# A change to a kernel

A Trainium2 kernel in raw Bass. Each change is traced through the code before it is run; then its result is given, and at the end why.

## The inputs

From the reference program:

~~~python
D_MODEL = 1024
BATCH = 1
SEQ = 256
DEPTH = 2
GRID_W = 64
CTX_LEN = 256
N_HEADS = 8
N_KV_HEADS = 2
HEAD_DIM = 64
GROUP = N_HEADS // N_KV_HEADS
WINDOW = 128
BLOCK = 128
ROPE_BASE = 10000.0
ROPE_FREQS = HEAD_DIM // 4
CONF_W = 256
CONF_K = 31
SC_W = 256
SC_K = 3
FN_W = 256
FN_GROUPS = 4
FN_GROUP_W = FN_W // FN_GROUPS
N_BRANCH = 4
Q_W = N_HEADS * HEAD_DIM
KV_W = N_KV_HEADS * HEAD_DIM
IN_SIZES = (Q_W, KV_W, KV_W, 2 * CONF_W, SC_W, SC_W, SC_W, FN_W, N_BRANCH * D_MODEL)
IN_W = Q_W + 2 * KV_W + 2 * CONF_W + 3 * SC_W + FN_W + N_BRANCH * D_MODEL
D_FF = 2816
FFN_K = 3
EPS = 1e-6
NEG_INF = -1e30
kernel_name = "hybrid_parallel_mixer_dit_block"
_drawn_inputs = setup_inputs
def setup_inputs(seed: int = 0) -> dict:
    key = jax.random.key(seed)
    ks = jax.random.split(key, 25)
    D = D_MODEL
    def nrm(k, shape, s):
        return jax.random.normal(k, shape, jnp.float32) * s
    return {
        "x": nrm(ks[0], (BATCH, SEQ, D), 1.0),
        "c": nrm(ks[1], (BATCH, D), 1.0),
        "ctx": nrm(ks[2], (BATCH, CTX_LEN, D), 1.0),
        "c_ctx": nrm(ks[3], (D,), 1.0),
        "w_ada": nrm(ks[4], (DEPTH, D, 6 * D), 0.5 * D ** -0.5),
        "b_ada": nrm(ks[5], (DEPTH, 6 * D), 0.02),
        "g_mix": 1.0 + nrm(ks[6], (DEPTH, D), 0.02),
        "w_in": nrm(ks[7], (DEPTH, D, IN_W), D ** -0.5),
        "attn_sink": nrm(ks[8], (DEPTH, N_HEADS), 1.0),
        "conf_dw_w": nrm(ks[9], (DEPTH, CONF_K, CONF_W), CONF_K ** -0.5),
        "conf_dw_b": nrm(ks[10], (DEPTH, CONF_W), 0.02),
        "conf_ln_g": 1.0 + nrm(ks[11], (DEPTH, CONF_W), 0.02),
        "conf_ln_b": nrm(ks[12], (DEPTH, CONF_W), 0.02),
        "sc_w": nrm(ks[13], (DEPTH, SC_K, SC_W), SC_K ** -0.5),
        "w_br_attn": nrm(ks[14], (DEPTH, Q_W, D), Q_W ** -0.5),
        "w_br_conf": nrm(ks[15], (DEPTH, CONF_W, D), CONF_W ** -0.5),
        "w_br_sconv": nrm(ks[16], (DEPTH, SC_W, D), SC_W ** -0.5),
        "w_br_fourier": nrm(ks[17], (DEPTH, FN_W, D), FN_W ** -0.5),
        "w_out": nrm(ks[18], (DEPTH, D, D), D ** -0.5),
        "g_ffn": 1.0 + nrm(ks[19], (DEPTH, D), 0.02),
        "w_up": nrm(ks[20], (DEPTH, D, 2 * D_FF), D ** -0.5),
        "ffn_dw_w": nrm(ks[21], (DEPTH, FFN_K, D_FF), FFN_K ** -0.5),
        "ffn_dw_b": nrm(ks[22], (DEPTH, D_FF), 0.02),
        "w_down": nrm(ks[23], (DEPTH, D_FF, D), D_FF ** -0.5),
        "g_final": 1.0 + nrm(ks[24], (D,), 0.02),
    }
def setup_inputs(seed=0):
    import zlib
    import numpy as np
    out = dict(_drawn_inputs(seed))
    spreads = {}
    factors = {'ctx': 3.307,
     'g_mix': 4.827,
     'attn_sink': 8.0,
     'conf_dw_b': 64.0,
     'conf_ln_g': 200.0,
     'conf_ln_b': 200.0,
     'g_ffn': 20.199,
     'ffn_dw_b': 29.533,
     'g_final': 23.077}
    for name, (base, spread) in spreads.items():
        noise = np.random.default_rng([zlib.crc32(name.encode()), seed]).standard_normal(out[name].shape)
        drawn = base * np.exp(spread * noise) if base else spread * noise
        out[name] = __import__('jax').numpy.asarray(drawn.astype(out[name].dtype))
    for name, factor in factors.items():
        out[name] = (out[name] * factor).astype(out[name].dtype)
    return out
~~~

## The kernel

This version passes the check below. Parts that the changes do not touch are left out, as marked.

~~~python
from contextlib import ExitStack
import concourse.bass as bass
from concourse import mybir
F32 = mybir.dt.float32
F32R = mybir.dt.float32r
BF16 = mybir.dt.bfloat16
ALU = mybir.AluOpType
ACT = mybir.ActivationFunctionType
AX = mybir.AxisListType
P = 128
D = 1024
DEPTH = 2
SEQ = 256
CTX = 256
KD = D // P
N_HEADS = 8
HEAD = 64
Q_W, KV_W = 512, 128
# ... lines 19 to 24 left out
NT = SEQ + CTX
PAD = (CONF_K - 1) // 2
SLOTS = 4
# ... lines 28 to 35 left out
for _name, _count, _tiles in PHASES:
    START[_name] = len(SIZE)
    LEN[_name] = _count
    SIZE += [_tiles] * _count
PER_LAYER = len(SIZE)
# ... lines 41 to 45 left out
FIRST_SLOTS = 6
FIRST_LEAD = AHEAD + 1
FIRST_LAG = [0, 0, 1, 2]
LAST_LATE, LAST_LAG = ("dn0", "dn1"), 3
POS = {_g: _p for _p, _g in enumerate(ORDER)}
REDUCE = {START["in"] + 16 if _g == 2 else ADA_START[_g] + 10 + (4 <= _g < 8) + (_g == 5): _g for _g in ADA_START}
# ... lines 52 to 58 stand in the diff
    if _n - AHEAD in ADA_AT:
        FILLS.append(("ada", ADA_AT[_n - AHEAD]))
PLACE = {_f: _p for _p, _f in enumerate(FILLS)}
def ada_vectors(a):
    return 2 if a < ADA_L or a % ADA_L < 16 else 1
ADA_STEPS, _s = {}, 0
# ... lines 65 to 69 left out
VEC, _at = {}, 0
for _name, _n in [("cc", 2 * KD), ("b_ada", DEPTH * ADA_L), ("g_mix", DEPTH * KD), ("g_ffn", DEPTH * KD),
                  ("g_final", KD), ("sink", DEPTH * N_HEADS), ("conf_w", DEPTH * TAPS), ("conf_b", DEPTH * 2),
                  ("ln_g", DEPTH * 2), ("ln_b", DEPTH * 2), ("sc_w", DEPTH * 2 * SC_K),
                  ("ffn_w", DEPTH * 2 * HALF_FF * 3), ("ffn_b", DEPTH * 2 * HALF_FF), ("eps", 1), ("one", 1)]:
    VEC[_name] = _at
# ... lines 76 to 82 stand in the diff
NMAT = _at
SQUARED = {1: 0, 2: 8, 3: 16, 4: 23}
SUMMED = {1: 0, 2: 7, 3: 14, 4: 20}
MEAN_IN, SPREAD_IN = 5, 10
def normed(r, s):
    return (2 * r if r < 4 else 7) + s + 1
class Step:
    def __init__(self, n, idx, i=None):
        self.n, self.idx, self.i = n, idx, i
# ... lines 92 to 98 left out
def walk(eng, layer, name, step, lead=0, skip=0, keep=0):
# ... lines 100 to 105 left out
    for idx in range(lead, min(skip * SLOTS, count)):
# ... lines 107 to 112 left out
    for idx in range(max(lead, groups * SLOTS), count):
        step(Step(first + idx, idx))
def program(nc, io):
    ctx = ExitStack()
    with ctx:
# ... lines 118 to 134 left out
        X = place("X", [KD, NT])
# ... lines 136 to 146 left out
        k_all = place("k", [NT])
        v = place("v", [NT // P, KV_W])
# ... lines 149 to 154 left out
        sqa = place("sqa", [NT])
        mat = place("mat", [NMAT])
# ... lines 157 to 161 left out
        nsink = place("nsink", [DEPTH * N_HEADS])
# ... lines 163 to 173 left out
        hid_lo = at("hid_lo", [HALF_FF, NT], F32R, y_off + 4 * HALF_FF * NT)
        x_in = at("x_in", [KD, NT], F32, q_off)
        ada_first = at("ada_first", [FIRST_SLOTS, KD, 2 * P], F32, y_off)
        assert y_off + 4 * FIRST_SLOTS * KD * 2 * P <= q_off + 4 * 5 * NT
        pc = at("pc", [2, NT], F32, y_off + 4 * 16 * NT)
# ... lines 179 to 184 stand in the diff
        assert 4 * NT * 4 <= 4 * 2 * KD * P
        x_g = at("x_g", [KD, SEQ], F32, h_off)
        y_out = at("y_out", [2, D], F32, h_off + 4 * KD * NT)
        psA = [ctx.enter_context(nc.psum_tensor(f"psA{b}", [P, 512], F32)) for b in range(4)]
        psB = [ctx.enter_context(nc.psum_tensor(f"psB{b}", [P, 512], F32)) for b in range(4)]
        def reduce_bank(n):
            if n < START["fn"]:
                return psB[0]
            return psB[n % 2 + (2 if START["cf"] <= n < START["out"] else 0)]
        spread_bank = [psB[3], psB[0]]
        out_bank = psB[2]
        last_bank = [psB[2], psB[1]]
        row_bank = [psB[1], psB[2], psB[3], psA[0]]
        def gate_bank(layer, n):
            return psA[2 * layer + n % 2]
        def mix_bank(layer, n):
            return psB[1] if layer and n % 2 else psB[3]
        def turn_bank(layer, half):
            return psB[0 if layer else half]
# ... lines 204 to 207 left out
        def sem(name):
            return ctx.enter_context(nc.semaphore(name))
        raw_full = [sem(f"raw_full{s}") for s in range(SLOTS)]
        first_in = [sem(f"first_in{c}") for c in range(KD)]
        first_mm, first_row, first_turn, first_mod, wide_zero = map(sem, (
            "first_mm", "first_row", "first_turn", "first_mod", "wide_zero"))
        first_sq, first_sum = sem("first_sq"), sem("first_sum")
        mats_late = sem("mats_late")
        x_full = [sem(f"x_full{j}") for j in range(4)]
        mats_in, vecs_in, x_again, stored = map(sem, ("mats_in", "vecs_in", "x_again", "stored"))
        band_in, band_done, gated = map(sem, ("band_in", "band_done", "gated"))
        head_done, rest_done = sem("head_done"), sem("rest_done")
        chunk_done = sem("chunk_done")
        evac = sem("evac")
        ada_acc, reduced = sem("ada_acc"), sem("ada_reduced")
        folded, v_mm, v_done, spread, sq_last, half_done, x_half = map(sem, (
            "folded", "v_mm", "v_done", "spread", "sq_last", "half_done", "x_half"))
        tap_pool = sem("tap_pool")
# ... lines 226 to 233 stand in the diff
        tap, ln_mean, ln_xc, ln_sq, ln_var, ln_root, ln_inv, ln_n, ln_silu, ln_head, ln_rest = map(sem, (
            "tap", "ln_mean", "ln_xc", "ln_sq", "ln_var", "ln_root", "ln_inv", "ln_n", "ln_silu", "ln_head",
            "ln_rest"))
        m_sum, m_head, m_rest = map(sem, ("m_sum", "m_head", "m_rest"))
        cv, silu, hid_head, hid_rest, fin = map(sem, ("cv", "silu", "hid_head", "hid_rest", "fin"))
        fin_act, x_scaled, x_scaled_last, rows = map(sem, ("fin_act", "x_scaled", "x_scaled_last", "rows"))
        def M(name, n=128, off=0):
            return mat[:, MAT[name] + off:MAT[name] + off + n]
# ... lines 242 to 245 left out
        def streams(layer):
            return 2 if layer == 0 else 1
# ... lines 248 to 261 left out
        def batches(layer):
            return [(s, qi, t) for qi in range(2) for t in range(4) for s in range(streams(layer))]
# ... lines 264 to 280 left out
        def _(sp):
            sp.dma_start(vec[:, :], io["vec"]).then_inc(vecs_in, 16)
            def slot_free(p, shift=0):
                if p >= SLOTS:
                    item, m = FILLS[p - SLOTS]
                    if item == "w":
                        sp.wait_ge(rest_done, m + 1 + shift)
                    else:
                        sp.wait_ge(ada_acc, ADA_STEPS[m])
            def load_ada(a):
                p = PLACE[("ada", a)]
                slot_free(p)
# ... lines 293 to 299 stand in the diff
                if c >= FIRST_SLOTS:
# ... lines 301 to 307 stand in the diff
                    src = io[f"w_{name}{layer}"]
                    def load(st):
                        if st.n < FIRST_LEAD:
                            return
                        p = PLACE[("w", st.n)]
                        slot_free(p, 0 if st.i is None else SLOTS * st.i)
                        dst = raw[:, p % SLOTS, 0:tiles * P]
                        if st.i is None:
                            sp.dma_start(dst, src[st.idx]).then_inc(raw_full[p % SLOTS], 16)
                            if st.n - AHEAD in ADA_AT:
                                load_ada(ADA_AT[st.n - AHEAD])
                        else:
                            sp.dma_start(dst, src[bass.ds(st.up(st.idx), 1)].rearrange("a p n -> p (a n)"))\
                                .then_inc(raw_full[p % SLOTS], 16)
                    walk(sp, layer, name, load, skip=LEN[name] if layer == 0 or name == "in" else 0)
                    if layer == 0 and name == "cf":
                        sp.wait_ge(chunk_done, START["fn"] + 1)
                        sp.wait_ge(tap, CONF_K)
                        sp.wait_ge(tap_pool, POOL_STEPS)
                        sp.wait_ge(o_mm, NB[0])
                        sp.wait_ge(evac, START["at"] + LEN["at"])
                        sp.dma_start(x_in[:, :, :], io["x"]).then_inc(x_again, 16)
            for piece in range(4):
                side, t = divmod(piece, 2)
                sp.wait_ge((fin, fin_act)[t], side + 1)
                sp.dma_start(io["out"][t, :, 512 * side:512 * side + 512], y_out[:, t, 512 * side:512 * side + 512])\
                    .then_inc(stored, 16)
            sp.wait_ge(stored, 16 * 4)
        @block.gpsimd
        def _(pool):
            pool.memset(csil_wide[:, :, :], 0.0).then_inc(wide_zero, 1)
            pool.memset(glu[:, :, :, :], 0.0).then_inc(pads, 1)
            pool.wait_ge(first_mm, KD)
            pool.memset(cx[:, :, :, :], 0.0).then_inc(pads, 1)
            for layer in range(DEPTH):
                if layer:
                    pool.wait_ge(chunk_done, PER_LAYER)
                    pool.memset(cx[:, :, :, :], 0.0).then_inc(pads, 1)
                    pool.memset(glu[:, :, :, :], 0.0).then_inc(pads, 1)
                S = streams(layer)
                T = SEQ * S
                n0 = layer * PER_LAYER
                part = both(sqb[:, 0:T], T)
                s0 = 12 * layer
                pool.wait_ge(evac, n0 + 12)
                for c in range(2):
                    w = 3 * (2 * layer + c)
                    u = both(pc[:, c, 0:T], T)
                    for step in range(6):
# ... lines 357 to 359 left out
                        if step == 5:
                            op = pool.tensor_tensor(u, u, both(pb(layer, c), T), ALU.mult)
                        elif step in (0, 1, 3):
                            op = pool.tensor_scalar(part if step else u, cx[:, c, 0:S, tap3:tap3 + SEQ],
                                                    V("sc_w", w + tap3), 0.0, ALU.mult, ALU.add)
                        else:
                            op = pool.tensor_tensor(u, u, part, ALU.add)
                        op.then_inc(sc_step, 1)
                dst = both(acc[:, 1, 0:T], T)
                c0 = POOL_STEPS * layer
                pool.wait_ge(sc_step, s0 + 12)
                pool.wait_ge(evac, n0 + LEN["in"])
                for j in range(CONF_K):
                    w = V("conf_w", TAPS * layer + CONF_K + j)
                    src = glu[:, 1, 0:S, j:j + SEQ]
                    if j == 0:
                        pool.tensor_scalar(dst, src, w, V("conf_b", 2 * layer + 1), ALU.mult, ALU.add)\
# ... lines 377 to 379 left out
                    pool.tensor_scalar(part, src, w, 0.0, ALU.mult, ALU.add).then_inc(tap_pool, 1)
                    pool.wait_ge(tap_pool, c0 + 2 * j + 1)
                    pool.tensor_tensor(dst, dst, part, ALU.add).then_inc(tap_pool, 1)
                def add(n, idx, o, src):
                    pool.wait_ge(evac, n + idx + 1)
                    dst = branch_sum(layer, o)
                    pool.tensor_tensor(dst, dst, src[:, 0:T], ALU.add).then_inc(m_sum, 1)
# ... lines 387 to 393 left out
                for f in range(2):
                    p0 = HALF_FF * (2 * layer + f)
                    def hidden_rest(st):
                        if st.idx % 2:
                            pair, b = st.idx // 2, (st.idx // 2) % 2
                            pool.wait_ge(hid_head, st.up(p0 + pair + 1, 2))
                            dst = hid_lo[:, bass.ds(st.up(pair, 2), 1), 0:T].rearrange("p a t -> p (a t)")
                            src = hid_hi[:, bass.ds(st.up(pair, 2), 1), 0:T].rearrange("p a t -> p (a t)")
# ... lines 402 to 409 left out
        def _(pe):
# ... lines 411 to 513 left out
            def mean_square(r, s):
                if s:
                    pe.wait_ge(root, normed(r, 0))
                for last, squares in enumerate((sqa, sqb)):
# ... lines 518 to 521 left out
                    for b in range(2 * s, 2 * s + 2):
                        mm = pe.matmul(psB[0][:, b:b + 1], squares[:, b * P:(b + 1) * P], M("mean")[:, 0:1],
                                       start=(not last and b == 2 * s), stop=bool(last), skip_group_check=True)
                mm.then_inc(stat, 1)
            def spread_inverse(r, s):
                pe.wait_ge(inv, normed(r, s))
                for b in range(2 * s, 2 * s + 2):
                    mm = pe.matmul(spread_bank[s][:, b * P:(b + 1) * P], root_col[:, b:b + 1].to_broadcast([P, P]),
                                   M("ident"), start=True, stop=True)
# ... lines 531 to 534 left out
            pe.wait_ge(mats_in, 16)
            pe.wait_ge(first_sum, KD - 1)
            for b in range(4):
                mm = pe.matmul(psB[0][:, b:b + 1], sqa[:, b * P:(b + 1) * P], M("mean")[:, 0:1], start=True, stop=True)
            mm.then_inc(stat, 2)
            pe.wait_ge(inv, 2)
            for b in range(4):
                mm = pe.matmul(spread_bank[b // 2][:, b * P:(b + 1) * P], root_col[:, b:b + 1].to_broadcast([P, P]),
                               M("ident"), start=True, stop=True)
# ... lines 544 to 559 left out
                        if kk == KD - 1:
                            mm.then_inc(chunk_done, 1)
                    if j == 0 and at_ + 1 < KD:
                        turn_first(at_ + 1)
            for layer in range(DEPTH):
                n0 = layer * PER_LAYER
# ... lines 566 to 572 stand in the diff
                            mm = pe.matmul(psB[tb][:, c * 256:(c + 1) * 256], f_in(layer, c)[:, tb * P:(tb + 1) * P],
                                           M("chan", 256), start=True, stop=True)
                        mm.then_inc(fc_mm, 1)
                def fourier_positions():
                    pe.wait_ge(fc, fc0 + T // P)
                    for s in range(streams(layer)):
                        for c in range(2):
                            out = psB[2 * s + c][:, 0:SEQ]
                            for h in range(2):
                                mid = f_mid(layer, 2 * s + h)
                                for part in range(2):
                                    mm = pe.matmul(out, mid[:, c, part * P:(part + 1) * P],
                                                   M("pos", SEQ, 512 * h + 256 * part),
                                                   start=(h == 0 and part == 0), stop=(h == 1 and part == 1))
                            mm.then_inc(fn_mm, 1)
                if layer:
                    lead(layer, "in", T, KD, h_hi, h_lo, (h_rest, 32 * layer), 2 * layer)
                for idx in range(AHEAD if layer else FIRST_LEAD, LEN["in"]):
                    st = Step(n0 + idx, idx)
                    reduce_in_front(st)
                    begin(st)
                    both_streams = idx in (12, 13)
                    if both_streams:
                        pe.wait_ge(h_rest, 32 * layer + 16)
# ... lines 597 to 614 stand in the diff
                        fourier_positions()
                    if idx == 15:
                        pe.wait_ge(evac, n0 + 14)
                        for b in range(NT // P):
                            mm = pe.transpose(psB[2][:, b * P:(b + 1) * P], tmp[1][:, b * P:(b + 1) * P], M("ident"))
                        mm.then_inc(v_mm, 1)
                un, b0 = batches(layer), B0[layer]
                def scores(k):
# ... lines 623 to 625 left out
                    if k == 0:
                        pe.wait_ge(rope, 15 * (layer + 1))
                        pe.wait_ge(v_done, layer + 1)
                        pe.wait_ge(evac, n0 + 16)
# ... lines 630 to 632 left out
                    for half in range(2):
                        rows = slice(64 * half, 64 * half + 64)
                        mm = pe.matmul(score_bank(layer, half)[:, 0:nk * P], q[rows, t, q0:q0 + P],
                                       k_all[rows, k0 * P:(k0 + nk) * P], start=True, stop=True)
# ... lines 637 to 642 left out
                def turn(k, half):
# ... lines 644 to 648 left out
                    for b in range(wide(layer, k) // P):
                        mm = pe.transpose(turn_bank(layer, half)[:, b * P:(b + 1) * P],
                                          prob2[:, half, b * P:(b + 1) * P], M("ident"))
# ... lines 652 to 673 left out
                def merge(st, hi, lo, tiles, place, mix, wait):
# ... lines 675 to 682 left out
                    for c in range(tiles):
                        mm = product(mix[:, 0:T], st, KD + c, hi[:, c, 0:T], lo[:, c, 0:T],
                                     c == 0, c == tiles - 1)
                    mm.then_inc(chunk_done, 1)
                for idx in range(LEN["fn"]):
                    st = Step(n0 + START["fn"] + idx, idx)
                    pe.wait_ge(sigd, 34 * layer + 2 + max(idx - 1, 0))
                    pe.wait_ge(evac, n0 + LEN["in"] - (2 if idx == 0 else 0))
# ... lines 691 to 801 left out
            def turn_rows(kk, t):
# ... lines 803 to 806 left out
                mm = pe.transpose(row_bank[2 * (kk // 4) + t][:, (kk % 4) * P:(kk % 4 + 1) * P],
                                  x_g[:, kk, t * P:(t + 1) * P], M("ident"))
# ... lines 809 to 812 left out
            final_mean(sqa, False)
# ... lines 814 to 823 left out
        def _(act):
            def head(st, tiles):
# ... lines 826 to 832 left out
                act.activation(w_hi[:, s, 0:tiles * P], raw[:, r, 0:tiles * P], ACT.Copy).then_inc(head_done, 1)
# ... lines 834 to 837 left out
            def square(count, o, T, direct, before):
# ... lines 839 to 842 left out
                src = X[:, o, 0:T] if isinstance(o, int) else X[:, bass.ds(o, 1), 0:T].rearrange("p a t -> p (a t)")
                act.activation((sqa if direct else sqb)[:, 0:T], src, ACT.Square).then_inc(sq_done, 1)
# ... lines 845 to 855 left out
            def norm_root(r, s):
                act.wait_ge(stat, normed(r, s))
                act.activation(root_col[:, 2 * s:2 * s + 2], psB[0][:, 2 * s:2 * s + 2], ACT.Sqrt,
# ... lines 859 to 876 left out
                        if norm_streams(r) > 1 and s == 0 and kk == 5:
                            norm_root(r, 1)
                        shifted_head(layer, which, s, kk)
            def shifted_head(layer, which, s, kk):
                cols = slice(s * SEQ, (s + 1) * SEQ)
# ... lines 882 to 887 stand in the diff
            act.wait_ge(wide_zero, 1)
            act.activation(csil_wide[:, :, 0:2], vec[:, VEC["cc"]:VEC["cc"] + 2 * KD].rearrange("p (k c) -> p k c", c=2),
                           ACT.Silu).then_inc(csil_done, 1)
            square_buf = [sqa, tmp[0], tmp[1], sqb]
            for kk in range(KD):
# ... lines 893 to 900 left out
            act.activation(root_col[:, :], psB[0][:, 0:4], ACT.Sqrt, bias=V("eps", 0)).then_inc(root, 2)
            for ahead in range(2):
                head(Step(ahead - AHEAD, 0), 8)
            for c in range(KD):
# ... lines 905 to 909 left out
                act.activation(ada_sum[:, c % 2, 0:2 * P], psB[1][:, 0:2 * P], ACT.Copy).then_inc(first_row, 1)
                for s in range(2):
                    cols = slice(s * SEQ, (s + 1) * SEQ)
                    act.wait_ge(ht, 2 * c + s + 1)
                    act.activation(h_hi[:, c, cols], tmp[c % 2][:, cols], ACT.Identity,
                                   bias=mod[:, 0, c, s:s + 1]).then_inc(h_head, 1)
            for layer in range(DEPTH):
                n0 = layer * PER_LAYER
                T = SEQ * streams(layer)
                if layer:
                    norm(layer, 0)
                for idx in range(LEN["in"]):
                    st = Step(n0 + idx, idx)
                    if st.n:
# ... lines 924 to 929 stand in the diff
                        act.wait_ge(band_in, 16)
                        act.activation(band[:, 2, :], M("ident"), ACT.Copy).then_inc(band_done, 1)
                        act.activation(band[:, 0:2, :], acc[:, 0, 0:2 * P].rearrange("p (m n) -> p m n", m=2), ACT.Copy)\
                            .then_inc(band_done, 1)
                    if idx == 11:
                        for tb in range(T // P):
                            act.wait_ge(fc_mm, fc0 + tb + 1)
                            act.activation(f_mid(layer, tb), psB[tb][:, :].rearrange("p (c n) -> p c n", c=2),
                                           ACT.Copy).then_inc(fc, 1)
                    if idx == 13:
                        for j in range(2 * streams(layer)):
                            s, c = divmod(j, 2)
                            act.wait_ge(fn_mm, fc0 + j + 1)
                            act.activation(y_hi[:, c, s * SEQ:(s + 1) * SEQ], psB[j][:, 0:SEQ], ACT.Copy)\
                                .then_inc(fn_head, 1)
                    if idx in (14, 16):
                        act.wait_ge(chunk_done, st.n + 1)
                        act.activation(sig[(idx - 14) // 2][:, 0:T], psA[st.slot][:, 0:T], ACT.Sigmoid)\
# ... lines 948 to 951 left out
                def weigh(k, half):
# ... lines 953 to 956 left out
                    act.activation(prob2[:, half, 0:wide(layer, k)], score_bank(layer, half)[:, 0:wide(layer, k)],
                                   ACT.Exp, bias=small[:, b % 2, 1, half:half + 1], scale=HEAD ** -0.5,
# ... lines 959 to 1021 left out
                for idx in range(LEN["at"]):
# ... lines 1023 to 1030 left out
                    if idx == 7:
                        act.wait_ge(ln_var, layer + 1)
                        act.activation(sqb[:, 0:T], psB[0][:, 0:T], ACT.Sqrt, bias=V("eps", 0),
                                       scale=float(D // CONF_W)).then_inc(ln_root, 1)
# ... lines 1035 to 1069 left out
                for f in range(2):
                    p0 = HALF_FF * (2 * layer + f)
                    def hidden_head(n, pair, b):
                        act.wait_ge(evac, n)
                        dst = hid_hi[:, bass.ds(pair, 1), 0:T].rearrange("p a t -> p (a t)")
                        act.activation(dst, sig[b][:, 0:T], ACT.Copy).then_inc(hid_head, 1)
                    def lift(st):
# ... lines 1077 to 1086 left out
                        else:
                            act.wait_ge(evac, st.up(st.n))
                            act.activation(tmp[b][:, 0:T], tmp[b][:, 0:T], ACT.Silu).then_inc(silu, 1)
# ... lines 1090 to 1096 left out
            act.wait_ge(inv, normed(2 * DEPTH, 0))
            for side in range(2):
                act.wait_ge(rows, 2 * side + 2)
# ... lines 1100 to 1102 left out
        def _(dve):
            def rest(st, tiles):
# ... lines 1105 to 1109 left out
                dve.tensor_tensor(w_lo[:, s, 0:tiles * P], raw[:, r, 0:tiles * P],
                                  w_hi[:, s, 0:tiles * P].bitcast(F32), ALU.subtract).then_inc(rest_done, 1)
            def size(st, name):
                return SIZE[START[name]] if st.i is not None else SIZE[(st.n + AHEAD) % PER_LAYER]
            def ada_step(a):
# ... lines 1115 to 1122 left out
                for vv in range(ada_vectors(a)):
                    w, dst, c = raw[:, p % SLOTS, 0:KD * P], ada_sum[:, vv, :], csil[:, kk, vv:vv + 1]
# ... lines 1125 to 1165 left out
            def add_square(count, T):
                r, o = divmod(count, 8)
                if 0 < o < 7:
# ... lines 1169 to 1171 left out
                    dve.tensor_tensor(sqa[:, 0:T], sqa[:, 0:T], sqb[:, 0:T], ALU.add).then_inc(sq_sum, 1)
            def add_stream_square(r, s):
# ... lines 1174 to 1176 left out
                dve.tensor_tensor(sqa[:, cols], sqa[:, cols], sqb[:, cols], ALU.add).then_inc(sq_sum, 1)
# ... lines 1178 to 1196 left out
            def inverse_root(r, s):
                dve.wait_ge(root, normed(r, s))
                dve.reciprocal(root_col[:, 2 * s:2 * s + 2], root_col[:, 2 * s:2 * s + 2]).then_inc(inv, 1)
# ... lines 1200 to 1221 left out
            def scaled(layer, which, s, kk):
# ... lines 1223 to 1225 left out
                dve.scalar_tensor_tensor(tmp[kk % 2][:, cols], X[:, kk, cols], gsc[:, which, s, kk:kk + 1],
                                         spread_bank[s][:, cols], ALU.mult, ALU.mult).then_inc(ht, 1)
            def shifted_rest(layer, which, s, kk):
                r, cols = 2 * layer + which, slice(s * SEQ, (s + 1) * SEQ)
                dve.wait_ge(h_head, 16 * r + KD * s + kk + 1)
                dve.scalar_tensor_tensor(h_lo[:, kk, cols], tmp[kk % 2][:, cols], mod[:, layer, 24 * which + kk, s:s + 1],
                                         h_hi[:, kk, cols].bitcast(F32), ALU.add, ALU.subtract).then_inc(h_rest, 1)
# ... lines 1233 to 1245 left out
            dve.reciprocal(root_col[:, :], root_col[:, :]).then_inc(inv, 2)
# ... lines 1247 to 1249 left out
            for c in range(KD):
                dve.wait_ge(first_turn, c + 1)
                dve.tensor_scalar(mod[:, 0, c, :], psB[2][:, 0:2], V("b_ada", c), None, ALU.add)
                dve.tensor_scalar(gsc[:, 0, :, c], psB[2][:, 2:4], first_bias[:, c:c + 1], V("g_mix", c),
                                  ALU.add, ALU.mult).then_inc(first_mod, 1)
# ... lines 1255 to 1257 left out
                for s in range(2):
                    cols = slice(s * SEQ, (s + 1) * SEQ)
                    dve.scalar_tensor_tensor(tmp[c % 2][:, cols], X[:, c, cols], gsc[:, 0, s, c:c + 1],
                                             spread_bank[s][:, cols], ALU.mult, ALU.mult).then_inc(ht, 1)
                for s in range(2):
                    cols = slice(s * SEQ, (s + 1) * SEQ)
                    dve.wait_ge(h_head, 2 * c + s + 1)
                    dve.scalar_tensor_tensor(h_lo[:, c, cols], tmp[c % 2][:, cols], mod[:, 0, c, s:s + 1],
                                             h_hi[:, c, cols].bitcast(F32), ALU.add, ALU.subtract).then_inc(h_rest, 1)
                if c < 2:
                    rest(Step(c + 2 - AHEAD, 0), 8)
            for layer in range(DEPTH):
                n0 = layer * PER_LAYER
                S = streams(layer)
# ... lines 1272 to 1274 left out
                dve.wait_ge(pads, 2 * (layer + 1))
                for idx in range(LEN["in"]):
                    st = Step(n0 + idx, idx)
# ... lines 1278 to 1284 left out
                    if idx == 13:
                        for j in range(2 * S):
                            s, c = divmod(j, 2)
                            dve.wait_ge(fn_head, 4 * layer + j + 1)
                            dve.tensor_tensor(y_lo[:, c, s * SEQ:(s + 1) * SEQ], psB[j][:, 0:SEQ],
                                              y_hi[:, c, s * SEQ:(s + 1) * SEQ].bitcast(F32), ALU.subtract)\
                                .then_inc(fn_rest, 1)
# ... lines 1292 to 1299 left out
                    elif idx in (7, 9):
                        c = (idx - 7) // 2
                        dve.wait_ge(evac, st.n)
                        dve.tensor_tensor(cx[:, c, 0:S, 1:1 + SEQ], both(ps[:, 0:T], T), both(pc[:, c, 0:T], T),
                                          ALU.mult).then_inc(evac, 1)
                    elif idx in (10, 11):
                        dve.tensor_copy(pb(layer, idx - 10), ps[:, 0:T]).then_inc(evac, 1)
                    elif idx == 12:
                        dve.tensor_copy(k_all[:, :], ps[:, :]).then_inc(evac, 1)
                    elif idx == 13:
                        dve.tensor_copy(tmp[1][:, :], ps[:, :]).then_inc(evac, 1)
                    elif idx in (15, 17):
                        c = (idx - 15) // 2
                        dve.wait_ge(sigd, 34 * layer + c + 1)
                        dve.tensor_tensor(glu[:, c, 0:S, PAD:PAD + SEQ], both(ps[:, 0:T], T),
                                          both(sig[c][:, 0:T], T), ALU.mult).then_inc(evac, 2)
                    if layer and idx < KD:
                        shifted_rest(layer, 0, 1, idx)
# ... lines 1318 to 1335 stand in the diff
                    w = V("conf_w", TAPS * layer + j)
                    src, dst = glu[:, 0, 0:S, j:j + SEQ], both(acc[:, 0, 0:T], T)
                    if j == 0:
                        dve.wait_ge(evac, n0 + LEN["in"])
                        op = dve.tensor_scalar(dst, src, w, V("conf_b", 2 * layer), ALU.mult, ALU.add)
                    else:
                        dve.wait_ge(tap, CONF_K * layer + j)
                        op = dve.scalar_tensor_tensor(dst, src, w, dst, ALU.mult, ALU.add)
                    op.then_inc(tap, 1)
                un, b0 = batches(layer), B0[layer]
                def peak(k):
# ... lines 1347 to 1349 left out
                    sink = nsink[:, layer * N_HEADS + t:layer * N_HEADS + t + 5:4]
# ... lines 1351 to 1355 left out
                    dve.scalar_tensor_tensor(sm[:, 1, :], sm[:, 0, :], -HEAD ** -0.5, sink, ALU.mult, ALU.min)\
# ... lines 1357 to 1359 left out
                def weight_sum(k):
# ... lines 1361 to 1363 left out
                    dve.tensor_tensor(sm[:, 4, :], sm[:, 2, :], sm[:, 3, :], ALU.add).then_inc(den, 1)
# ... lines 1365 to 1372 left out
                def branch(name, b, place=None):
                    def step(st):
# ... lines 1375 to 1397 left out
                        sg = (sig if b == 3 else gsig)[st.n % 2][:, 0:T]
                        ps = (psB[st.n % 2] if b == 3 else mix_bank(layer, st.n))[:, 0:T]
                        if b == 0:
                            t = branch_sum(layer, o)
                        else:
                            t = (tmp if b == 3 else gtmp)[st.n % 2][:, 0:T]
# ... lines 1404 to 1406 left out
                        dve.scalar_tensor_tensor(t, sg, 1.0, ps, ALU.add, ALU.mult).then_inc(evac, 1)
# ... lines 1408 to 1415 left out
                def merged_rest(o):
                    dve.wait_ge(m_head, 8 * layer + o + 1)
                    dve.scalar_tensor_tensor(mg_lo[:, o, 0:T], branch_sum(layer, o), 0.5,
                                             mg_hi[:, o, 0:T].bitcast(F32), ALU.mult, ALU.subtract).then_inc(m_rest, 1)
# ... lines 1420 to 1424 left out
                for idx in range(LEN["at"]):
# ... lines 1426 to 1456 left out
                    if idx == 4:
                        dve.wait_ge(ln_mean, layer + 1)
                        for c in range(2):
                            dve.scalar_tensor_tensor(acc[:, c, 0:T], psB[2][:, 0:T], -float(D // CONF_W),
                                                     acc[:, c, 0:T], ALU.mult, ALU.add).then_inc(ln_xc, 1)
# ... lines 1462 to 1468 left out
                def residual(name, which, r, ada_col):
                    def step(st):
# ... lines 1471 to 1475 left out
                        for s in range(S):
# ... lines 1477 to 1479 left out
                            if st.i is None:
                                dst, src = X[:, st.idx, cols], old[:, st.idx, cols]
                                g = mod[:, layer, ada_col + st.idx, s:s + 1]
                            else:
                                dst = X[:, bass.ds(o, 1), cols].rearrange("p a t -> p (a t)")
                                src = dst
                                g = mod[:, layer, bass.ds(o + ada_col, 1), s:s + 1].rearrange("p a b -> p (a b)")
                            op = dve.scalar_tensor_tensor(dst, bank[:, cols], g, src, ALU.mult, ALU.add)
# ... lines 1488 to 1493 left out
                def all_residuals(name, r, ada_col):
                    sts = [Step(n0 + START[name] + idx, idx) for idx in range(LEN[name])]
# ... lines 1496 to 1501 left out
                for f in range(2):
                    p0 = HALF_FF * (2 * layer + f)
                    def lift(st):
# ... lines 1505 to 1508 left out
                        if st.idx % 2 == 0:
                            w = 3 * p0 + 3 * pair
                            c0 = 2 * p0 + 2 * pair
                            t3, p3 = both(tmp[b][:, 0:T], T), both(ps, T)
                            dve.wait_ge(cv, st.up(c0 + 1, 4))
                            dve.scalar_tensor_tensor(t3[:, :, 1:SEQ], p3[:, :, 0:SEQ - 1], Vd("ffn_w", st.up(w, 6)),
                                                     t3[:, :, 1:SEQ], ALU.mult, ALU.add).then_inc(cv, 1)
                            dve.wait_ge(cv, st.up(c0 + 2, 4))
                            dve.scalar_tensor_tensor(t3[:, :, 0:SEQ - 1], p3[:, :, 1:SEQ],
                                                     Vd("ffn_w", st.up(w + 2, 6)), t3[:, :, 0:SEQ - 1],
                                                     ALU.mult, ALU.add).then_inc(evac, 1)
                        else:
# ... lines 1521 to 1523 left out
                            dve.tensor_tensor(sig[b][:, 0:T], ps, tmp[b][:, 0:T], ALU.mult).then_inc(evac, 1)
# ... lines 1525 to 1533 left out
            dve.tensor_scalar(x_g[:, KD - 1, :], X[:, KD - 1, 0:SEQ], V("g_final", KD - 1), None, ALU.mult)\
                .then_inc(x_scaled_last, 1)
            inverse_root(2 * DEPTH, 0)
            dve.wait_ge(inv, normed(2 * DEPTH, 0))
            for side in range(2):
                dve.wait_ge(rows, 2 * side + 1)
                dve.tensor_scalar(y_out[:, 0, 512 * side:512 * side + 512], row_bank[2 * side][:, :],
                                  root_col[:, 0:1], None, ALU.mult).then_inc(fin, 1)
def constants():
    import numpy as np
    m = np.zeros((P, NMAT), np.float64)
    def put(name, a, off=0):
        m[:a.shape[0], MAT[name] + off:MAT[name] + off + a.shape[1]] = a
# ... lines 1547 to 1559 stand in the diff
    put("chan", np.kron(np.eye(2), np.sin(ang)), 128)
    n = np.arange(SEQ)
    ang = 2 * np.pi * (np.outer(n, n) % SEQ) / SEQ
    scale = 1.0 / np.sqrt(SEQ * 64)
    for h in range(2):
        put("pos", np.cos(ang)[h * P:(h + 1) * P] * scale, 512 * h)
        put("pos", -np.sin(ang)[h * P:(h + 1) * P] * scale, 512 * h + 256)
    m = m.astype(np.float32)
    inv = np.float32(10000.0) ** (-np.arange(16, dtype=np.float32) / np.float32(16))
    pos = np.stack([n // 64, n % 64]).astype(np.float32)
    a = np.zeros((64, SEQ), np.float32)
    for axis in range(2):
# ... lines 1572 to 1578 stand in the diff
    import concourse.bacc as bacc
    from concourse.bass_utils import run_bass_kernel_spmd as run
    a = {name: np.asarray(x) for name, x in inputs.items()}
    def tiles(w):
        kk, mm = w.shape
        return w.reshape(kk // P, P, mm // P, P).transpose(2, 0, 1, 3)
    def chunks(t):
        n, c = t.shape[:2]
        return np.ascontiguousarray(t.transpose(0, 2, 1, 3).reshape(n, P, c * P))
    def channels(x):
        return x.T.reshape(-1, P, x.shape[0]).transpose(1, 0, 2)
    arrays = {"mat": constants()}
    i = np.arange(P)
    arrays["band"] = np.concatenate([np.where(i[None, :] <= i[:, None], 0.0, -1e30),
                                     np.where(i[None, :] >= i[:, None], 0.0, -1e30)], axis=1).astype(np.float32)
    heads = np.concatenate([np.arange(HEAD) + HEAD * h for t in range(4) for h in (t, t + 4)])
    arrays["x"] = np.ascontiguousarray(np.concatenate([channels(a["x"][0]), channels(a["ctx"][0])], axis=2))
    vec = np.zeros((P, NVEC), np.float32)
    def put(name, cols, off=0):
        vec[:, VEC[name] + off:VEC[name] + off + cols.shape[1]] = cols
    put("cc", np.stack([a["c"][0].reshape(KD, P), a["c_ctx"].reshape(KD, P)], 2).transpose(1, 0, 2).reshape(P, -1))
    put("b_ada", a["b_ada"].reshape(-1, P).T)
    put("g_mix", a["g_mix"].reshape(-1, P).T)
    put("g_ffn", a["g_ffn"].reshape(-1, P).T)
    put("g_final", a["g_final"].reshape(-1, P).T)
    put("sink", np.broadcast_to(a["attn_sink"].reshape(1, -1), (P, DEPTH * N_HEADS)))
    put("conf_w", a["conf_dw_w"].reshape(DEPTH, CONF_K, 2, P).transpose(3, 0, 2, 1).reshape(P, -1))
    put("conf_b", a["conf_dw_b"].reshape(-1, P).T)
    put("ln_g", a["conf_ln_g"].reshape(-1, P).T)
    put("ln_b", a["conf_ln_b"].reshape(-1, P).T)
    put("sc_w", a["sc_w"].reshape(DEPTH, SC_K, 2, P).transpose(3, 0, 2, 1).reshape(P, -1))
    put("ffn_w", a["ffn_dw_w"].reshape(DEPTH, 3, 2 * HALF_FF, P).transpose(3, 0, 2, 1).reshape(P, -1))
    put("ffn_b", a["ffn_dw_b"].reshape(-1, P).T)
# ... lines 1612 to 1614 left out
    arrays["w_ada"] = np.ascontiguousarray(a["w_ada"].reshape(DEPTH, KD, P, 6, D).transpose(0, 3, 1, 2, 4)
                                           .reshape(-1, P, D))
    arrays["w_first"] = np.ascontiguousarray(a["w_ada"][0].reshape(KD, P, 6, KD, P)[:, :, 0:2]
                                             .transpose(3, 1, 0, 2, 4).reshape(KD, P, -1))
    for layer in range(DEPTH):
        w = a["w_in"][layer]
        at = np.cumsum([0, Q_W, KV_W, KV_W, 2 * CONF_W, SC_W, SC_W, SC_W, FN_W])
        wq, wk, wv, wcf, wb, wc, wx, wf = (tiles(w[:, s:e]) for s, e in zip(at[:-1], at[1:]))
        wq = tiles(w[:, heads])
        gates = tiles(w[:, at[-1]:]).reshape(4, KD, KD, P, P)
        arrays[f"w_in{layer}"] = chunks(np.concatenate(
            [wq, wf, wc[0:1], wx[0:1], wc[1:2], wx[1:2], wb, wk, wv, wcf[2:3], wcf[0:1], wcf[3:4], wcf[1:2]]))
        br = [tiles(a["w_br_attn"][layer][heads]), tiles(a["w_br_conf"][layer]), tiles(a["w_br_sconv"][layer]),
              tiles(a["w_br_fourier"][layer])]
        for name, b in (("fn", 3), ("sc", 2), ("cf", 1)):
            arrays[f"w_{name}{layer}"] = chunks(np.concatenate([gates[b], br[b]], axis=1))
        at_chunks = [gates[0][2 * g + part] if part < 2 else np.concatenate([br[0][2 * g], br[0][2 * g + 1]])
                     for g, part in AT_ORDER]
        arrays[f"w_at{layer}"] = chunks(np.stack(at_chunks))
        arrays[f"w_out{layer}"] = chunks(tiles(a["w_out"][layer]))
        up = tiles(a["w_up"][layer]).reshape(2, 2, HALF_FF, KD, P, P)
        down = tiles(a["w_down"][layer])
        for f in range(2):
            arrays[f"w_up{f}{layer}"] = chunks(up[:, f].transpose(1, 0, 2, 3, 4).reshape(2 * HALF_FF, KD, P, P))
            arrays[f"w_dn{f}{layer}"] = chunks(down[:, f * HALF_FF:(f + 1) * HALF_FF])
    nc = bacc.Bacc("TRN2", target_bir_lowering=False, num_devices=1)
    io = {name: nc.dram_tensor(name, x.shape, F32, kind="ExternalInput").ap() for name, x in arrays.items()}
    io["out"] = nc.dram_tensor("out", (SEQ // P, P, D), F32, kind="ExternalOutput").ap()
    program(nc, io)
    r = run(nc, [arrays], core_ids=[0])
    return np.ascontiguousarray(r.results[0]["out"].reshape(1, SEQ, D))
~~~

## The check

Each version is built for the chip and then run in the instruction-level simulator with its race detector on. The run must end, and the outputs must be finite and agree with the reference within bounds. A version can fail by a data race, a semaphore race, a deadlock, NaN or inf, wrong values, a read of memory that it has not written, or a refusal by the build. The simulator fills memory that was never written with NaN and refuses most reads of bytes that still belong to an earlier tile.

## Change 1, to the kernel above

~~~diff
--- before.py
+++ after.py
@@ -52,7 +52,8 @@
 ADA_END = {ADA_START[_g] + 8: _g for _g in ADA_START}
 ADA_AT = {ADA_START[_g] + _k: 8 * _g + _k for _g in ADA_START for _k in range(8)}
 assert len(ADA_AT) == DEPTH * ADA_L - ADA_A and max(REDUCE) < PER_LAYER - 1
-ROT_AT = {5: 0, 6: 1, 7: 2, 8: 3, 14: 4}
+ROPE_AT = {5: 0, 6: 1, 7: 2, 8: 3, 14: 4}
+SWAP_AT = {2: 0, 3: 1, 4: 2, 5: 3, 13: 4}
 FILLS = []
 for _n in range(TOTAL):
     FILLS.append(("w", _n))
@@ -76,7 +77,7 @@
     _at += _n
 NVEC = _at
 MAT, _at = {}, 0
-for _name, _n in [("ident", 128), ("mean", 128), ("fold", 32), ("rot", 128), ("chan", 256), ("pos", 1024),
+for _name, _n in [("ident", 128), ("mean", 128), ("fold", 32), ("chan", 256), ("pos", 1024),
                   ("cos", 256), ("sin", 256)]:
     MAT[_name] = _at
     _at += _n
@@ -179,6 +180,7 @@
         cx = at("cx", [2, 2, SEQ + 2], F32, y_off + 4 * 18 * NT)
         tmp = [at(f"tmp{b}", [NT], F32, t_off + 4 * NT * b) for b in range(2)]
         sig = [at(f"sig{b}", [NT], F32, t_off + 4 * NT * (2 + b)) for b in range(2)]
+        swap = [sig[j // 2][:, SEQ * (j % 2):SEQ * (j % 2 + 1)] for j in range(4)] + [sqa[:, 0:SEQ]]
         qsig = [q[:, b, :] for b in range(2)]
         gtmp = [at(f"gtmp{b}", [NT], F32, sum_off + 4 * NT * b) for b in range(2)]
         gsig = [at(f"gsig{b}", [NT], F32, sum_off + 4 * NT * (2 + b)) for b in range(2)]
@@ -226,8 +228,8 @@
         csil_done, nsink_done, mod_done, gsc_done = map(sem, ("csil_done", "nsink_done", "mod_done", "gsc_done"))
         sq_done, sq_sum, stat, root, inv, ht, h_head, h_rest = map(sem, (
             "sq_done", "sq_sum", "stat", "root", "inv", "ht", "h_head", "h_rest"))
-        pads, rot, rope, fc_mm, fc, fn_mm, fn_head, fn_rest = map(sem, (
-            "pads", "rot", "rope", "fc_mm", "fc", "fn_mm", "fn_head", "fn_rest"))
+        pads, swapped, rope, fc_mm, fc, fn_mm, fn_head, fn_rest = map(sem, (
+            "pads", "swapped", "rope", "fc_mm", "fc", "fn_mm", "fn_head", "fn_rest"))
         sc_step, sc_head, sc_rest, sigd = map(sem, ("sc_step", "sc_head", "sc_rest", "sigd"))
         s_mm, negm, expd, den, pn, t_mm, pt, o_mm, o_head, o_rest = map(sem, (
             "s_mm", "negm", "expd", "den", "pn", "t_mm", "pt", "o_mm", "o_head", "o_rest"))
@@ -293,7 +295,7 @@
                 sp.dma_start(raw[:, p % SLOTS, 0:KD * P], io["w_ada"][a]).then_inc(raw_full[p % SLOTS], 16)
             for j in range(4):
                 sp.dma_start(X[:, 2 * j:2 * j + 2, :], io["x"][:, 2 * j:2 * j + 2, :]).then_inc(x_full[j], 16)
-            sp.dma_start(mat[:, 0:MAT["rot"]], io["mat"][:, 0:MAT["rot"]]).then_inc(mats_in, 16)
+            sp.dma_start(mat[:, 0:MAT["chan"]], io["mat"][:, 0:MAT["chan"]]).then_inc(mats_in, 16)
             for c in range(KD):
                 for n in ([0, 1], [2], [3])[c] if c < 3 else []:
                     sp.dma_start(raw[:, n, 0:KD * P], io["w_in0"][n]).then_inc(raw_full[n], 16)
@@ -301,7 +303,7 @@
                     sp.wait_ge(first_mm, c - FIRST_SLOTS + 1)
                 sp.dma_start(ada_first[:, c % FIRST_SLOTS, :, :].rearrange("p k n -> p (k n)"), io["w_first"][c])\
                     .then_inc(first_in[c], 16)
-            sp.dma_start(mat[:, MAT["rot"]:NMAT], io["mat"][:, MAT["rot"]:NMAT]).then_inc(mats_late, 16)
+            sp.dma_start(mat[:, MAT["chan"]:NMAT], io["mat"][:, MAT["chan"]:NMAT]).then_inc(mats_late, 16)
             sp.dma_start(acc[:, 0, 0:2 * P], io["band"]).then_inc(band_in, 16)
             for layer in range(DEPTH):
                 for name, _, tiles in PHASES:
@@ -566,7 +568,8 @@
                 T = SEQ * streams(layer)
                 fc0 = 4 * layer
                 def fourier_channels():
-                    pe.wait_ge(rope, 15 * layer + 12)
+                    if layer == 0:
+                        pe.wait_ge(mats_late, 16)
                     pe.wait_ge(evac, n0 + 6)
                     for tb in range(T // P):
                         for c in range(2):
@@ -597,18 +600,6 @@
                     cols = NT if both_streams else T
                     from_h(st, cols, psA[st.slot][:, 0:cols]).then_inc(chunk_done, 1)
                     reduction_read(st, 1)
-                    if idx in ROT_AT:
-                        j = ROT_AT[idx]
-                        if layer == 0 and j == 0:
-                            pe.wait_ge(mats_late, 16)
-                        pe.wait_ge(evac, n0 + (j if j < 4 else 12) + 1)
-                        if j >= 2:
-                            pe.wait_ge(rope, 15 * layer + 3 * (j - 2) + 1)
-                        if j == 4:
-                            pe.wait_ge(fn_rest, fc0 + 2 * streams(layer))
-                        src = q[:, j, 0:SEQ] if j < 4 else k_all[:, 0:SEQ]
-                        pe.matmul(psB[1 + 2 * (j % 2)][:, 0:SEQ], M("rot"), src, start=True, stop=True)\
-                            .then_inc(rot, 1)
                     if idx == 10:
                         fourier_channels()
                     if idx == 12:
@@ -882,6 +873,11 @@
                 act.wait_ge(ht, 16 * (2 * layer + which) + KD * s + kk + 1)
                 act.activation(h_hi[:, kk, cols], tmp[kk % 2][:, cols], ACT.Identity,
                                bias=mod[:, layer, 24 * which + kk, s:s + 1]).then_inc(h_head, 1)
+            def swap_halves(n0, j):
+                act.wait_ge(evac, n0 + (j if j < 4 else 12) + 1)
+                src = q[:, j, 0:SEQ] if j < 4 else k_all[:, 0:SEQ]
+                for h in range(2):
+                    act.dma_start(swap[j].rearrange("(g h i) n -> g h i n", g=4, h=2)[:, h], src.rearrange("(g h i) n -> g h i n", g=4, h=2)[:, 1 - h]).then_inc(swapped, 16)
             act.wait_ge(vecs_in, 16)
             act.activation(csil[:, :, :].rearrange("p k c -> p (k c)"), vec[:, VEC["cc"]:VEC["cc"] + 2 * KD],
                            ACT.Silu)
@@ -924,6 +920,8 @@
                         head(st, size(st, layer, "in"))
                     if layer and idx < KD:
                         shifted_head(layer, 0, 1, idx)
+                    if idx in SWAP_AT:
+                        swap_halves(n0, SWAP_AT[idx])
                     fc0 = 4 * layer
                     if layer == 0 and idx == 8:
                         act.wait_ge(mats_late, 16)
@@ -1318,18 +1316,17 @@
                     if idx == 16:
                         dve.wait_ge(v_mm, layer + 1)
                         dve.tensor_copy(v[:, :, :].rearrange("p b n -> p (b n)"), psB[2][:, :]).then_inc(v_done, 1)
-                    if idx in ROT_AT:
-                        j = ROT_AT[idx]
+                    if idx in ROPE_AT:
+                        j = ROPE_AT[idx]
                         dst = q[:, j, 0:SEQ] if j < 4 else k_all[:, 0:SEQ]
                         r = 15 * layer + 3 * j
-                        dve.wait_ge(rot, 5 * layer + j + 1)
-                        if j >= 2:
-                            dve.wait_ge(rope, r - 3)
-                        dve.tensor_tensor(tmp[j % 2][:, 0:SEQ], psB[1 + 2 * (j % 2)][:, 0:SEQ], M("sin", SEQ),
-                                          ALU.mult).then_inc(rope, 1)
+                        if layer == 0 and j == 0:
+                            dve.wait_ge(mats_late, 16)
+                        dve.wait_ge(swapped, 32 * (5 * layer + j + 1))
+                        dve.tensor_tensor(swap[j], swap[j], M("sin", SEQ), ALU.mult).then_inc(rope, 1)
                         dve.tensor_tensor(dst, dst, M("cos", SEQ), ALU.mult).then_inc(rope, 1)
                         dve.wait_ge(rope, r + 2)
-                        dve.tensor_tensor(dst, dst, tmp[j % 2][:, 0:SEQ], ALU.add).then_inc(rope, 1)
+                        dve.tensor_tensor(dst, dst, swap[j], ALU.add).then_inc(rope, 1)
                     if layer == 0:
                         ada_behind(st)
                 def conv_tap(j):
@@ -1547,13 +1544,6 @@
     put("ident", np.eye(P))
     put("mean", np.full((P, P), 1.0 / D))
     put("fold", np.tile(np.eye(32), (4, 1)))
-    r = np.zeros((P, P))
-    for g in range(P // 32):
-        for j in range(16):
-            a, b = 32 * g + j, 32 * g + 16 + j
-            r[b, a] = -1.0
-            r[a, b] = 1.0
-    put("rot", r)
     c = np.arange(64)
     ang = 2 * np.pi * np.outer(c, c) / 64
     put("chan", np.kron(np.eye(2), np.cos(ang)))
@@ -1572,7 +1562,8 @@
         for half in range(2):
             a[axis * 32 + half * 16:axis * 32 + half * 16 + 16] = pos[axis][None, :] * inv[:, None]
     m[:, MAT["cos"]:MAT["cos"] + SEQ] = np.tile(np.cos(a), (2, 1))
-    m[:, MAT["sin"]:MAT["sin"] + SEQ] = np.tile(np.sin(a), (2, 1))
+    side = np.where(np.arange(P) % 32 < 16, -1.0, 1.0)[:, None].astype(np.float32)
+    m[:, MAT["sin"]:MAT["sin"] + SEQ] = np.tile(np.sin(a), (2, 1)) * side
     return m
 def kernel(**inputs):
     import numpy as np
~~~

### Trace

1. Hunks in order.
 - ROT_AT becomes ROPE_AT (DVE) and SWAP_AT = {2:0, 3:1, 4:2, 5:3, 13:4} (ACT).
 - "rot" leaves MAT, so NMAT shrinks by 128.
 - `swap`: four 256-column halves of sig[0], sig[1], and sqa[:, 0:256].
 - Semaphore `rot` becomes `swapped`.
 - SP splits `mat` at MAT["chan"] instead of MAT["rot"].
 - PE's fourier_channels: wait on rope 15*layer+12 replaced by mats_late in layer 0.
 - PE's rotation matmuls into psB[1]/psB[3] removed.
 - ACT gains swap_halves: two DMAs per j, each +16 on `swapped`.
 - ACT calls it inside the "in" loop.
 - DVE's rope block reads swap[j] instead of PSUM and tmp.
 - constants(): the rotation matrix is gone, and "sin" carries a sign.

2. Is the algebra kept? The old matrix gave out[a] = -q[b] and out[b] = q[a], with a the low 16 rows of a 32-row group and b the high 16. The new copy intends swap low = q high and swap high = q low. `side` is -1 where row % 32 < 16, else +1. The product is -sin*q[b] for the low rows and +sin*q[a] for the high rows. cos and sin have equal angles in both halves. The arithmetic agrees.

3. Are the matrices present before use? The early DMA covers ident, mean and fold, which stand before "chan". The late DMA covers chan, pos, cos and sin. DVE waits `mats_late` >= 16 before its first sin read in layer 0 (j=0, idx 5), and PE waits for it in fourier_channels before reading chan. Both DMAs and constants() take offsets from the same MAT. This closes.

4. Rope counts: three increments per j, five j per layer, 15 in all, as `rope >= 15*(layer+1)` in scores requires. At j=0, r=0 and `wait_ge(rope, 2)` covers the sin and cos products. At j=4, layer 1, r=27, the wait is for 29 and the final count is 30.

5. Can the new waits form a cycle? Swap 0 at ACT idx 2 waits evac n0+1, from DVE idx 0. Swap 3 at ACT idx 5 waits n0+4, from DVE idx 3. DVE idx 5 needs swap 0 and DVE idx 8 needs swap 3, both issued by ACT at or before idx 5. Swap 4 at ACT idx 13 waits n0+13, from DVE idx 12, and DVE consumes it at idx 14. Each printed wait points to earlier work, so no cycle appears.

6. Are the swap buffers free? The sigmoid writes sig[0] at ACT idx 14 after chunk_done of idx 14. The SLOTS = 4 scheme would put PE there only after the evacuation of idx 10, which is behind the idx 5 to 8 ropes in DVE's program. The exact `begin` wait is omitted. Old readers of sig in layer 0's FFN are mostly in omitted lines too. sqa held norm sums that PE read before `stat`, long before idx 13. Nothing printed shows a clash.

7. The removed PE wait on rope 12 also held fourier_channels behind DVE idx 8. It now needs evac n0+6 only (in layer 0 also `mats_late`), plus what `begin` of idx 10 waits for. In layer 1, psB[0] is spread_bank[1], read by `scaled(...)` for the second stream around idx < 8. Could the write to psB[0] at PE idx 10 meet the kk=7 read? The place of that `scaled` call (lines 1278 to 1284) and `begin` are left out, so this remains possible but undecided. The old rotation readers of psB[1] and psB[3] are gone, so they need no wait.

8. The DMA access pattern: `"(g h i) n -> g h i n"` followed by [:, h] gives dims g (4, step 32 partitions), i (16, step one partition) and n (256). Does a non-leading dim step partitions? Yes, i does, on both source and destination. The Trainium skill's DMA page says such an SBUF pattern builds and runs but takes the partition from dim 0 only and applies later steps within that partition's row. On the chip, i=1 would then go a full row past the start in partition 32g, into other bytes. The 16-row block copy would not take place. Whether the simulator applies the flat view or the chip's is not printed. Under the chip's view the values are wrong; under the flat view the copy is right.

9. The completion semaphore. ACT issues for j=0 two DMAs (h=0, 1), then at idx 3 two more for j=1, at idx 4 two for j=2, and at idx 5 two for j=3, all `.then_inc(swapped, 16)`. What does ACT wait for between them? In `swap_halves`, only evac n0+1, n0+2, n0+3, n0+4, from DVE's PSUM copies at idx 0 to 3; `head` and, in layer 1, `shifted_head` have waits of their own. None of these waits for `swapped`, since DVE's first such wait is at idx 5. So up to eight DMAs are in flight on one semaphore, which can add up to 128.

10. DVE at idx 5 does `wait_ge(swapped, 32*(0+1))`, meaning both DMAs of j=0. Can 32 be made up otherwise? The Trainium skill's DMA page says that completion is not FIFO per issuing engine, and that two in-flight DMAs sharing a semaphore let later increments fill an earlier wait. For example, early increments of the j=1 copies can help make 32 while h=1 of j=0 is still writing swap[0] and reading q[:, 0]. DVE then multiplies swap[0] and overwrites q[:, 0] with the cos product. The same holds for 64 at idx 6 and 96 at idx 7. The 128 at idx 8 is exact, because swap 4 is issued only after evac n0+13. Layer 1 repeats this with 192, 224 and 256.

11. Is there another order that rescues it? The ACT queue's issue order does not settle which copies' increments make up 32. The kernel elsewhere gives each in-flight buffer its own semaphore (`x_full[j]`, `first_in[c]`, `raw_full[slot]`), and `stored` is waited for only at its full total of 64. Nothing printed bounds the `swapped` overlap. The ambiguous wait is structural and does not depend on which DMA happens to finish first.

12. Weighing. The wait of 32 on `swapped`, which increments of different DMAs can meet, is built into the program and comes at the first rope step. A data race on swap[0] and q[:, 0] is its consequence. The partition-stepping pattern is a second fault on the chip, giving wrong values if the simulator models it. The psB[0] question in layer 1 is later and uncertain. The forecast is that the race detector will report the shared semaphore first.

Verdict before the run: it fails with a semaphore race (chance of passing: 13 in 100).

### Result

The version was refused by the build.

~~~text
AssertionError: Cannot rearrange SBTensorHandle or PSumTensorHandle across different partitions
  line 1634, in kernel: program(nc, io)
  line 814, in program: @block.scalar
  line 924, in _: swap_halves(n0, SWAP_AT[idx])
  line 880, in swap_halves: act.dma_start(swap[j].rearrange("(g h i) n -> g h i n", g=4, h=2)[:, h], src.rearrange("(g h i) n -> g h i n", g=4, h=2)[:, 1 - h]).then_inc(swapped, 16)
~~~

## Trying a fix

Step 8 found it: the refused line 880 splits partitions into `g` and `i`. The repair supplies eight 16-row slices per `j`. Steps 9 and 10 require a semaphore per `j`, waited at 128 per layer; step 7 requires the dropped `rope` wait before `psB[0]` is written.

~~~diff
--- before.py
+++ after.py
@@ -229,6 +229,7 @@
         sq_done, sq_sum, stat, root, inv, ht, h_head, h_rest = map(sem, (
             "sq_done", "sq_sum", "stat", "root", "inv", "ht", "h_head", "h_rest"))
-        pads, swapped, rope, fc_mm, fc, fn_mm, fn_head, fn_rest = map(sem, (
-            "pads", "swapped", "rope", "fc_mm", "fc", "fn_mm", "fn_head", "fn_rest"))
+        pads, rope, fc_mm, fc, fn_mm, fn_head, fn_rest = map(sem, (
+            "pads", "rope", "fc_mm", "fc", "fn_mm", "fn_head", "fn_rest"))
+        swapped = [sem(f"swapped{j}") for j in range(5)]
         sc_step, sc_head, sc_rest, sigd = map(sem, ("sc_step", "sc_head", "sc_rest", "sigd"))
         s_mm, negm, expd, den, pn, t_mm, pt, o_mm, o_head, o_rest = map(sem, (
@@ -571,4 +572,5 @@
                     if layer == 0:
                         pe.wait_ge(mats_late, 16)
+                    pe.wait_ge(rope, 15 * layer + 12)
                     pe.wait_ge(evac, n0 + 6)
                     for tb in range(T // P):
@@ -877,6 +879,7 @@
                 act.wait_ge(evac, n0 + (j if j < 4 else 12) + 1)
                 src = q[:, j, 0:SEQ] if j < 4 else k_all[:, 0:SEQ]
-                for h in range(2):
-                    act.dma_start(swap[j].rearrange("(g h i) n -> g h i n", g=4, h=2)[:, h], src.rearrange("(g h i) n -> g h i n", g=4, h=2)[:, 1 - h]).then_inc(swapped, 16)
+                for g in range(8):
+                    r0, r1 = 16 * g, 16 * (g ^ 1)
+                    act.dma_start(swap[j][r0:r0 + 16, :], src[r1:r1 + 16, :]).then_inc(swapped[j], 16)
             act.wait_ge(vecs_in, 16)
             act.activation(csil[:, :, :].rearrange("p k c -> p (k c)"), vec[:, VEC["cc"]:VEC["cc"] + 2 * KD],
@@ -1323,5 +1326,5 @@
                         if layer == 0 and j == 0:
                             dve.wait_ge(mats_late, 16)
-                        dve.wait_ge(swapped, 32 * (5 * layer + j + 1))
+                        dve.wait_ge(swapped[j], 128 * (layer + 1))
                         dve.tensor_tensor(swap[j], swap[j], M("sin", SEQ), ALU.mult).then_inc(rope, 1)
                         dve.tensor_tensor(dst, dst, M("cos", SEQ), ALU.mult).then_inc(rope, 1)
~~~

Each DMA now names one run of 16 partitions, and `16 * (g ^ 1)` picks the other half of its 32-row group. Eight increments of 16 make 128 per layer, so only the full total passes each wait. The restored `rope` wait adds no cycle, since swap 3 is issued at ACT index 5. The remaining risks are four more semaphores and left-out uses of `sig` and `sqa`; they leave a pass likelier than not. Chance of passing: 73 in 100.

The patched version passed the check.

The run confirms that the build accepts the slices and that this version passes; it was not run on a chip. The patch cures the fault for the check. "Step 8 found it" is true only of the line: step 8 saw the split of the partitions, but did not foresee that the build would refuse it. "step 7 requires the dropped `rope` wait" is false: step 7 calls that clash "possible but undecided". The wait guesses at left-out lines, no run tested it alone, and it gives up the overlap of `fourier_channels` with the ropes of j=2 and j=3.

## Why change 1 failed

The deciding rule comes from the build's message: a `rearrange` of a raw SBUF or PSUM tensor handle (`SBTensorHandle`, `PSumTensorHandle`) may not split its partition axis. The Trainium skill's DMA page states the ground beneath it: on the SBUF side of a DMA the partition is taken from dim 0 alone. Before the change a matmul with `M("rot")` moved the rows, so no operand had to regroup partitions.

On a chip. The build refuses this version, so no program exists and nothing reaches a chip.

The trace in hindsight. Step 8 fell short, and step 12 with it. Step 8 saw that i steps partitions in a non-leading dim, then cited the DMA page's statement that such a pattern "builds and runs" and weighed only two simulator views. It did not test whether `rearrange` on an on-chip tensor would accept `(g h i)` on its partition axis. The printed SBUF rearranges, such as `"p a t -> p (a t)"` and `"p (k c) -> p k c"`, keep `p` whole; of the printed lines the changed one alone splits it, which marked it as the riskiest.

Step 12 then ranked the shared semaphore first, although a refusal by the build would come before any race detection.

The race of steps 9 to 11 was not run. Its counts hold: 32, 64 and 96 in layer 0 and 192, 224 and 256 in layer 1 can be met by other copies' increments. The patched version does not have it: each `swapped[j]` receives 8 × 16 = 128 per layer, and the wait is for `128 * (layer + 1)`.

To carry over. When a change adds a `rearrange` on an SBUF or PSUM operand, check whether it splits the partition axis, and treat a refusal by the builder as a possible outcome before weighing races or values.
